# A change to a kernel

A Trainium2 kernel in Tile for eight cores. Each change is traced through the code before it is run; then its result is given, and at the end why.

## The reference

~~~python
import math
import jax, jax.numpy as jnp
from jax import lax
import numpy as np
D_MODEL = 2048
BATCH = 1
SEQ = 256
DEPTH = 1
CHUNK = 64
Q_BLOCK = 128
FOX_HEADS = 8
FOX_HEAD_DIM = 128
DIFF_HEADS = 8
DIFF_QK_DIM = 64
DIFF_HEAD_DIM = 2 * DIFF_QK_DIM
ROPE_DIM = DIFF_QK_DIM // 4
ROPE_THETA = 500000.0
D_FF = 5504
CONV_WIDTH = 3
EPS = 1e-6
NEG_INF = -1e30
FOX_W = FOX_HEADS * FOX_HEAD_DIM
DIFF_W = DIFF_HEADS * DIFF_HEAD_DIM
MIX_W = FOX_W + DIFF_W
IN_COLS = 3 * FOX_W + FOX_HEADS + 3 * DIFF_W
kernel_name = "hybrid_fox_diffattn_convffn"
def rms_norm(x, g):
    xf = x.astype(jnp.float32)
    y = xf * lax.rsqrt(jnp.mean(xf * xf, axis=-1, keepdims=True) + EPS)
    return (y * g.astype(jnp.float32)).astype(x.dtype)
def partial_rope(x, cos, sin):
    half = ROPE_DIM // 2
    xr, xp = x[..., :ROPE_DIM], x[..., ROPE_DIM:]
    x1, x2 = xr[..., :half], xr[..., half:]
    c = cos[None, :, None, None, :].astype(x.dtype)
    s = sin[None, :, None, None, :].astype(x.dtype)
    rot = jnp.concatenate([x1 * c - x2 * s, x2 * c + x1 * s], axis=-1)
    return jnp.concatenate([rot, xp], axis=-1)
def mixer_layer(x, norm1_g, w_in, b_forget, fox_q_g, fox_k_g, diff_q_g, diff_k_g,
                lam_q1, lam_k1, lam_q2, lam_k2, diff_subln_g, w_out, layer_idx):
    B, S, _ = x.shape
    nb = S // Q_BLOCK
    lambda_init = 0.8 - 0.6 * math.exp(-0.3 * layer_idx)
    h = rms_norm(x, norm1_g)
    proj = h @ w_in
    cuts = [FOX_W, 2 * FOX_W, 3 * FOX_W, 3 * FOX_W + FOX_HEADS,
            3 * FOX_W + FOX_HEADS + DIFF_W, 3 * FOX_W + FOX_HEADS + 2 * DIFF_W]
    fq, fk, fv, flog, dq, dk, dv = jnp.split(proj, cuts, axis=-1)
    pos = jnp.arange(S, dtype=jnp.int32)
    fq = rms_norm(fq.reshape(B, S, FOX_HEADS, FOX_HEAD_DIM), fox_q_g)
    fk = rms_norm(fk.reshape(B, S, FOX_HEADS, FOX_HEAD_DIM), fox_k_g)
    fv = fv.reshape(B, S, FOX_HEADS, FOX_HEAD_DIM)
    log_f = jax.nn.log_sigmoid(flog.astype(jnp.float32) + b_forget.astype(jnp.float32))
    c = jnp.cumsum(log_f, axis=1)
    fq_blk = fq.reshape(B, nb, Q_BLOCK, FOX_HEADS, FOX_HEAD_DIM).transpose(1, 0, 3, 2, 4)
    cq_blk = c.reshape(B, nb, Q_BLOCK, FOX_HEADS).transpose(1, 0, 3, 2)
    fk_h = fk.transpose(0, 2, 1, 3)
    fv_h = fv.transpose(0, 2, 1, 3)
    ck = c.transpose(0, 2, 1)
    inv_freq = ROPE_THETA ** (-jnp.arange(0, ROPE_DIM, 2, dtype=jnp.float32) / ROPE_DIM)
    ang = pos.astype(jnp.float32)[:, None] * inv_freq[None, :]
    cos, sin = jnp.cos(ang), jnp.sin(ang)
    dq = partial_rope(rms_norm(dq.reshape(B, S, DIFF_HEADS, 2, DIFF_QK_DIM), diff_q_g), cos, sin)
    dk = partial_rope(rms_norm(dk.reshape(B, S, DIFF_HEADS, 2, DIFF_QK_DIM), diff_k_g), cos, sin)
    dv_h = dv.reshape(B, S, DIFF_HEADS, DIFF_HEAD_DIM).transpose(0, 2, 1, 3)
    dq_blk = dq.reshape(B, nb, Q_BLOCK, DIFF_HEADS, 2, DIFF_QK_DIM).transpose(1, 0, 3, 4, 2, 5)
    dk_h = dk.transpose(0, 2, 3, 1, 4)
    lam = (jnp.exp(jnp.sum(lam_q1.astype(jnp.float32) * lam_k1.astype(jnp.float32)))
           - jnp.exp(jnp.sum(lam_q2.astype(jnp.float32) * lam_k2.astype(jnp.float32)))
           + lambda_init)
    qpos_blk = pos.reshape(nb, Q_BLOCK)
    fox_scale = FOX_HEAD_DIM ** -0.5
    diff_scale = DIFF_QK_DIM ** -0.5
    def attend_block(args):
        fq_b, cq_b, dq_b, qpos = args
        s_f = jnp.einsum('bhqd,bhkd->bhqk', fq_b, fk_h).astype(jnp.float32) * fox_scale
        s_f = s_f + cq_b[..., :, None] - ck[..., None, :]
        frame_mask = pos[None, :] <= qpos[:, None]
        p_f = jax.nn.softmax(jnp.where(frame_mask, s_f, NEG_INF), axis=-1)
        o_f = jnp.einsum('bhqk,bhkd->bhqd', p_f.astype(fv_h.dtype), fv_h)
        s_d = jnp.einsum('bhcqd,bhckd->bhcqk', dq_b, dk_h).astype(jnp.float32) * diff_scale
        chunk_mask = (pos[None, :] // CHUNK) <= (qpos[:, None] // CHUNK)
        p_d = jax.nn.softmax(jnp.where(chunk_mask, s_d, NEG_INF), axis=-1)
        a_d = p_d[:, :, 0] - lam * p_d[:, :, 1]
        o_d = jnp.einsum('bhqk,bhkd->bhqd', a_d.astype(dv_h.dtype), dv_h)
        o_d = rms_norm(o_d, diff_subln_g) * (1.0 - lambda_init)
        return o_f, o_d
    o_f, o_d = lax.map(attend_block, (fq_blk, cq_blk, dq_blk, qpos_blk))
    o_f = o_f.transpose(1, 0, 3, 2, 4).reshape(B, S, FOX_W)
    o_d = o_d.transpose(1, 0, 3, 2, 4).reshape(B, S, DIFF_W)
    mixed = jnp.concatenate([o_f, o_d], axis=-1)
    return x + mixed @ w_out
def conv_ffn(x, norm2_g, w_up, conv_w, conv_b, w_down):
    h = rms_norm(x, norm2_g)
    u = h @ w_up
    u = lax.conv_general_dilated(
        u, conv_w[:, None, :].astype(u.dtype), window_strides=(1,),
        padding=[(CONV_WIDTH - 1, 0)], dimension_numbers=('NWC', 'WIO', 'NWC'),
        feature_group_count=2 * D_FF) + conv_b
    gate, val = jnp.split(u, 2, axis=-1)
    return x + (jax.nn.silu(gate) * val) @ w_down
def setup_float32(seed: int = 0) -> dict:
    key = jax.random.key(0)
    ks = jax.random.split(key, 20)
    f32 = jnp.float32
    nrm = lambda k, shape, s: jax.random.normal(k, shape, f32) * s
    gain = lambda k, shape: 1.0 + 0.02 * jax.random.normal(k, shape, f32)
    return {
        "x": jax.random.normal(ks[0], (BATCH, SEQ, D_MODEL), f32),
        "norm1_g": gain(ks[1], (DEPTH, D_MODEL)),
        "w_in": nrm(ks[2], (DEPTH, D_MODEL, IN_COLS), D_MODEL ** -0.5),
        "b_forget": 3.0 + 0.5 * jax.random.normal(ks[3], (DEPTH, FOX_HEADS), f32),
        "fox_q_g": gain(ks[4], (DEPTH, FOX_HEAD_DIM)),
        "fox_k_g": gain(ks[5], (DEPTH, FOX_HEAD_DIM)),
        "diff_q_g": gain(ks[6], (DEPTH, DIFF_QK_DIM)),
        "diff_k_g": gain(ks[7], (DEPTH, DIFF_QK_DIM)),
        "lam_q1": nrm(ks[8], (DEPTH, DIFF_QK_DIM), 0.1),
        "lam_k1": nrm(ks[9], (DEPTH, DIFF_QK_DIM), 0.1),
        "lam_q2": nrm(ks[10], (DEPTH, DIFF_QK_DIM), 0.1),
        "lam_k2": nrm(ks[11], (DEPTH, DIFF_QK_DIM), 0.1),
        "diff_subln_g": gain(ks[12], (DEPTH, DIFF_HEAD_DIM)),
        "w_out": nrm(ks[13], (DEPTH, MIX_W, D_MODEL), MIX_W ** -0.5),
        "norm2_g": gain(ks[14], (DEPTH, D_MODEL)),
        "w_up": nrm(ks[15], (DEPTH, D_MODEL, 2 * D_FF), D_MODEL ** -0.5),
        "conv_w": nrm(ks[16], (DEPTH, CONV_WIDTH, 2 * D_FF), CONV_WIDTH ** -0.5),
        "conv_b": nrm(ks[17], (DEPTH, 2 * D_FF), 0.02),
        "w_down": nrm(ks[18], (DEPTH, D_FF, D_MODEL), D_FF ** -0.5),
    }
def reference_float32(x, norm1_g, w_in, b_forget, fox_q_g, fox_k_g, diff_q_g, diff_k_g,
              lam_q1, lam_k1, lam_q2, lam_k2, diff_subln_g, w_out, norm2_g,
              w_up, conv_w, conv_b, w_down):
    for l in range(DEPTH):
        x = mixer_layer(x, norm1_g[l], w_in[l], b_forget[l], fox_q_g[l], fox_k_g[l],
                        diff_q_g[l], diff_k_g[l], lam_q1[l], lam_k1[l], lam_q2[l],
                        lam_k2[l], diff_subln_g[l], w_out[l], l)
        x = conv_ffn(x, norm2_g[l], w_up[l], conv_w[l], conv_b[l], w_down[l])
    return x
_drawn_inputs = setup_float32
def setup_float32(seed=0):
    import zlib
    import numpy as np
    out = dict(_drawn_inputs(seed))
    spreads = {}
    factors = {'norm1_g': 2.754,
     'fox_q_g': 8.0,
     'fox_k_g': 8.0,
     'diff_q_g': 4.749,
     'diff_k_g': 5.14,
     'lam_k1': 8.0,
     'lam_q2': 8.0,
     'diff_subln_g': 5.8,
     'norm2_g': 4.179,
     'conv_b': 4.385}
    for name, (base, spread) in spreads.items():
        noise = np.random.default_rng([zlib.crc32(name.encode()), seed]).standard_normal(out[name].shape)
        drawn = base * np.exp(spread * noise) if base else spread * noise
        out[name] = __import__('jax').numpy.asarray(drawn.astype(out[name].dtype))
    for name, factor in factors.items():
        out[name] = (out[name] * factor).astype(out[name].dtype)
    return out
def setup_inputs():
    return {k: jnp.asarray(v).astype(jnp.bfloat16) for k, v in setup_float32(0).items()}
def reference(**inputs):
    out = reference_float32(**{k: v.astype(jnp.float32) for k, v in inputs.items()})
    return jax.tree.map(lambda v: v.astype(jnp.bfloat16), out)
~~~

## The kernel

This version passes the check below.

~~~python
import numpy as np
import ml_dtypes
import concourse.bass as bass
from concourse import mybir
F32 = mybir.dt.float32
BF = mybir.dt.bfloat16
HF = mybir.dt.float16
ALU = mybir.AluOpType
ACTF = mybir.ActivationFunctionType
AX = mybir.AxisListType
ET = mybir.EngineType
GROUP = [list(range(8))]
EPS = 1e-6
S8 = ("core_a", "core_b", "hbm")
def input_shard_spec():
    return {
        "w_out": (None, None, S8),
        "w_down": (None, None, S8),
        "norm2_g": (None, S8),
        "norm1_g": (None, S8),
        "x": (None, None, S8),
    }
NF = 48
GATES = (13, 15, 16)
def _tables():
    cf = np.zeros((2, 128, NF), np.float32)
    cb = np.zeros((2, 128, 256), np.float32)
    p = np.arange(128)
    inv = 500000.0 ** (-np.arange(0, 16, 2, dtype=np.float32) / np.float32(16))
    for t in range(2):
        fox = 1.0 if t == 0 else 0.0
        nm = np.zeros(128) if t == 0 else ((p % 64) < 16).astype(np.float32)
        cf[t, :, 0] = fox
        cf[t, :, 1] = 1 - fox
        cf[t, :, 2] = fox * 128 ** -0.5
        cf[t, :, 3] = (1 - fox) * 64 ** -0.5
        cf[t, :, 4] = 1.0 if t == 0 else (p < 64)
        cf[t, :, 5] = 0.0 if t == 0 else (p >= 64)
        cf[t, :, 6] = (1 / 128 if t == 0 else 1 / 64) ** 0.5
        cf[t, :, 7] = EPS
        cf[t, :, 8] = nm
        cf[t, :, 9] = 1 - nm
        cf[t, :, 10] = -0.5 * (1 - fox)
        cf[t, :, 11] = 1.0
        for b in range(2):
            ang = (p + 128 * b).astype(np.float32)[:, None] * inv[None, :]
            cf[t, :, 16 + 16 * b : 24 + 16 * b] = np.cos(ang) if t else 1.0
            cf[t, :, 24 + 16 * b : 32 + 16 * b] = np.sin(ang) if t else 0.0
        cf[t, :, 12] = -fox
        ok = (p[None, :] <= p[:, None]) if t == 0 else ((p[None, :] // 64) <= (p[:, None] // 64))
        m = np.where(ok, 0.0, -1e30)
        cb[t, :, 0:128] = m
        cb[t, :, 128:256] = -fox * (p[:, None] <= p[None, :])
    return cf, cb.astype(ml_dtypes.bfloat16), np.eye(128, dtype=ml_dtypes.bfloat16), np.eye(128, dtype=np.float16)
def _pb(ap, n):
    return ap[0:1, :].broadcast_to([128, n])
def kernel(tc, ins, outs):
    nc = tc.nc
    V, A, P, T, SP = nc.vector, nc.scalar, nc.gpsimd, nc.tensor, nc.sync
    x, w_in, w_out = ins["x"], ins["w_in"], ins["w_out"]
    w_up, w_down, out = ins["w_up"], ins["w_down"], outs[0]
    cf_np, cb_np, id_np, idh_np = _tables()
    cf_d = nc.inline_tensor(cf_np, name="cfconst")
    cb_d = nc.inline_tensor(cb_np, name="cbconst")
    id_d = nc.inline_tensor(id_np, name="idconst")
    idh_d = nc.inline_tensor(idh_np, name="idhconst")
    def rsq(dst, src, eps, scale=-0.5):
        A.activation(dst, src, ACTF.Ln, bias=eps)
        return A.activation(dst, dst, ACTF.Exp, scale=scale)
    def sync_after(inst, prev):
        tc.add_manual_dep(inst, prev.name, mybir.DependencyInfo(mybir.DependencyClass.Sync, mybir.DependencyReason.DATA), reason="pace")
    with tc.sbuf_pool(name="sb", bufs=1) as sb, tc.tile_pool(name="ps", bufs=2, space=bass.MemoryType.PSUM) as ps:
        def st(shape, dt, name):
            return sb.tile(shape, dt, name=name)
        def pst(shape, dt, tag):
            return ps.tile(shape, dt, tag=tag, name="ps" + tag, bufs={"v": 1, "x": 1}.get(tag, 2))
        ident = st([128, 128], BF, "ident")
        identh = st([128, 128], HF, "identh")
        g1r = st([2, 128], BF, "g1r")
        g2r = st([2, 128], BF, "g2r")
        xo = st([128, 2, 256], BF, "xo")
        SP.dma_start(out=xo[:], in_=x[0].rearrange("(b p) c -> p b c", p=128))
        A.dma_start(out=ident[:], in_=id_d[:, :])
        A.dma_start(out=g1r[:], in_=ins["norm1_g"][0, :].rearrange("(k p) -> k p", p=128))
        A.dma_start(out=identh[:], in_=idh_d[:, :])
        prow = st([1, 640], BF, "prow")
        for nm, o, n in [("fox_q_g", 0, 128), ("fox_k_g", 128, 128), ("diff_q_g", 256, 64), ("diff_k_g", 320, 64)]:
            P.dma_start(out=prow[:, o : o + n], in_=ins[nm][0:1, :])
        wo = st([128, 16, 256], BF, "wo")
        def ldo(c):
            return wo[:, 4 * c : 4 * c + 4], w_out[0, 512 * c : 512 * c + 512, :].rearrange("(k p) c -> p k c", p=128)
        o_, i_ = ldo(0)
        SP.dma_start(out=o_, in_=i_)
        wq = sb.tile([128, 16, 512], BF, name="wq", tag="wq")
        wv = st([128, 16, 256], BF, "wv")
        wz = st([128, 16, 2], BF, "wz")
        cf = st([128, NF], F32, "cf")
        cb = st([128, 256], BF, "cb")
        pid = SP.partition_id()
        ty = pid // 4
        jj = pid % 4
        qoff = ty * 3080 + jj * 256
        goff = pid * 688
        hold = {}
        def wsl(k0, kn, off, n):
            return w_in[0, k0 * 128 : (k0 + kn) * 128, bass.ds(off, n)].rearrange("(k p) c -> p k c", p=128)
        def ldw(k0, kn, j):
            dst = wq[:, k0 : k0 + kn, 256 * j : 256 * j + 256] if j < 2 else wv[:, k0 : k0 + kn, :]
            return SP.dma_start(out=dst, in_=wsl(k0, kn, qoff + 1024 * j, 256))
        sp_order = tc.manual_schedule(engines={ET.SP})
        sp_order.__enter__()
        SP.dma_start(out=cf[:], in_=cf_d[bass.ds(ty, 1), :, :].rearrange("a p f -> (a p) f"))
        ldw(0, 4, 0)
        ldw(0, 4, 1)
        hold["x"] = ldw(4, 4, 0)
        ldw(4, 4, 1)
        for c in range(2, 4):
            ldw(4 * c, 4, 0)
            ldw(4 * c, 4, 1)
        SP.dma_start(out=wz[:], in_=wsl(0, 16, jj * 2 + 3072, 2))
        bfr = st([128, 2], BF, "bfr")
        SP.dma_start(out=bfr[:], in_=_pb(ins["b_forget"][:, bass.ds(jj * 2, 2)], 2))
        ldw(0, 8, 2)
        SP.dma_start(out=cb[:], in_=cb_d[bass.ds(ty, 1), :, :].rearrange("a p f -> (a p) f"))
        ldw(8, 8, 2)
        cvr = st([11, 4, 128], BF, "cvr")
        V.memset(cvr[:], 0.0)
        pace = []
        def paced(out_, in_, depth=3):
            i = SP.dma_start(out=out_, in_=in_)
            if len(pace) >= depth:
                sync_after(_ins(i), _ins(pace[-depth]))
            pace.append(i)
            return i
        for c in range(1, 4):
            paced(*ldo(c))
        wu = st([128, 16, 1376], BF, "wu")
        def ldu(c0, c1):
            for g in range(2):
                for c in range(4):
                    paced(wu[:, 4 * c : 4 * c + 4, 688 * g + c0 : 688 * g + c1],
                          w_up[0, 512 * c : 512 * c + 512, bass.ds(goff + 5504 * g + c0, c1 - c0)].rearrange("(k p) c -> p k c", p=128))
        ldu(0, 256)
        for g in range(2):
            o = goff + 5504 * g
            SP.dma_start(out=cvr[5 * g : 5 * g + 5, 0:3, :], in_=ins["conv_w"][0, :, bass.ds(o, 640)].rearrange("j (i p) -> i j p", p=128))
            SP.dma_start(out=cvr[5 * g : 5 * g + 5, 3, :], in_=ins["conv_b"][0, bass.ds(o, 640)].rearrange("(i p) -> i p", p=128))
            SP.dma_start(out=cvr[10:11, 0:3, 64 * g : 64 * g + 48], in_=ins["conv_w"][0:1, :, bass.ds(o + 640, 48)])
            SP.dma_start(out=cvr[10:11, 3, 64 * g : 64 * g + 48], in_=ins["conv_b"][0:1, bass.ds(o + 640, 48)])
        ldu(256, 512)
        ldu(512, 688)
        wd = st([128, 8, 6, 256], BF, "wd")
        for r in range(8):
            paced(wd[:, r, 0:5], w_down[0, r * 688 : r * 688 + 640, :].rearrange("(k p) c -> p k c", p=128), 2)
        paced(wd[0:48, :, 5, :], w_down[0].rearrange("(r q) c -> q r c", q=688)[640:688], 2)
        sp_order.__exit__(None, None, None)
        subr = st([128, 1], BF, "subr")
        def small_loads(gate):
            def pd(**kw):
                sync_after(_ins(P.dma_start(**kw)), gate)
            for nm, o, n in [("lam_q1", 384, 64), ("lam_k1", 448, 64), ("lam_q2", 512, 64), ("lam_k2", 576, 64)]:
                pd(out=prow[:, o : o + n], in_=ins[nm][0:1, :])
            pd(out=subr[:], in_=ins["diff_subln_g"][0, :].rearrange("(p o) -> p o", o=1))
            pd(out=g2r[:], in_=ins["norm2_g"][0, :].rearrange("(k p) -> k p", p=128))
            P.memset(vb[:, :, :, 0:2], 0.0)
            P.memset(wl[:, :, 48:64], 0.0)
            for b in range(2):
                P.memset(act[b][2][:], 0.0)
        A.preload_act_table_set("natural_log_exp_and_others")
        fl, dl, ffs, dds, m0, m1, ssc, epc, nmc, omc, mhd, one, nfx = (cf[:, i : i + 1] for i in range(13))
        onesb = st([128, 128], BF, "onesb")
        V.memset(onesb[:], 1.0)
        onef = st([1, 1], F32, "onef")
        V.memset(onef[:], 1.0)
        vcur = []
        def warm(n):
            if not vcur:
                vcur.append(pst([128, 512], F32, "v"))
            for _ in range(n):
                T.matmul(vcur[-1][:, 256:512], wrm[:, 0:128], wrm[:], start=(len(vcur) == 1), stop=(len(vcur) == 1), skip_group_check=True)
        gt = st([128, 4], F32, "gt")
        wrm = st([128, 256], BF, "wrm")
        V.memset(wrm[:], 0.0)
        junk = st([128, 256], BF, "junk")
        ssp = st([128, 2], F32, "ssp")
        sxa = st([128, 8, 2], F32, "sxa")
        ssx = st([128, 2], F32, "ssx")
        r1 = st([128, 2], F32, "r1")
        epr = st([128, 2], F32, "epr")
        epe = st([128, 1], F32, "epe")
        V.memset(epe[:], EPS)
        cco = st([128, 2], F32, "cco")
        V.memset(cco[:], 1.0)
        xTb = st([128, 8, 2, 2, 128], HF, "xT")
        xTo = st([128, 2, 2, 128], HF, "xTo")
        G = st([128, 2, 128], F32, "G")
        gcol = st([128, 4], F32, "gcol")
        CC = st([128, 2, 2, 16], HF, "CC")
        SS = st([128, 2, 2, 16], HF, "SS")
        Gr = st([128, 2, 16], F32, "Gr")
        gsub = st([128, 1], F32, "gsub")
        U = st([128, 128], F32, "U")
        kT = st([128, 2, 256], HF, "kT")
        vS = st([128, 2, 256], HF, "vS")
        lf = st([128, 2, 2], F32, "lf")
        Ms = [st([128, 8, 2, 128], HF, f"M{b}") for b in range(2)]
        Xs = [[st([128, 8, 128], HF, f"X{b}{h}") for h in range(2)] for b in range(2)]
        x1 = [st([128, 2, 128], HF, f"x1{b}") for b in range(2)]
        R2 = [st([128, 128], F32, f"R2{b}") for b in range(2)]
        vb = st([128, 6, 2, 258], BF, "vb")
        cvf = st([128, 4, 11], F32, "cvf")
        wl = st([128, 16, 112], BF, "wl")
        act = [[st([128, 2, 128], BF, f"act{b}{g}") for g in range(3)] for b in range(2)]
        ATw = sb.tile([128, 4, 8, 2, 128], BF, name="ATw", tag="wq")
        ATx = [st([128, 8, 2, 128], BF, f"ATx{g}") for g in range(2)]
        AT = [[ATw[:, g] for g in range(3)], [ATw[:, 3], ATx[0][:], ATx[1][:]]]
        fs = [st([128, 256], BF, f"fs{b}") for b in range(2)]
        fax = st([128, 2, 2048], BF, "fax")
        def gather(dst, src, stream, pat="R p f -> S p R f"):
            with tc.collective(replica_groups=GROUP, shared_outs=[dst[:]], sems=1, stream=stream) as cc:
                inc = cc.remote_dma_broadcast_einops(dst[:], src, remote_sem=cc.sems[0], repeat=pat)
                cc.wait_inc(cc.sems[0], inc, acquire=[dst[:]])
        def xown(b):
            pt = pst([128, 2, 128], BF, "t")
            for k in range(2):
                T.transpose(pt[:, k], xo[:, b, k * 128 : (k + 1) * 128], ident[:])
            i = V.tensor_tensor(xTo[:, b], pt[:], gt[:, 0:2].unsqueeze(2).broadcast_to([128, 2, 128]), ALU.mult)
            if b:
                gather(xTb, xTo[:], "xt", "R p b h f -> S p R b h f")
            return i
        def ssq():
            for b in range(2):
                A.activation(junk[:], xo[:, b], ACTF.Square, scale=2048 ** -0.5, accum_out=ssp[:, b : b + 1])
            gather(sxa, ssp[:], "ssx")
        def ssqfin():
            V.tensor_reduce(ssx[:], sxa[:].rearrange("p r b -> p b r"), AX.X, ALU.add)
            rsq(r1[:], ssx[:], epe[:])
            V.tensor_scalar(epr[:], ssx[:], EPS, EPS, ALU.add, ALU.mult)
        def xT(b, k):
            return xTb[:, k // 2, b, k % 2]
        qks = [pst([128, 512], F32, "a") for _ in range(2)]
        def qkp(b, k0, k1):
            for k in range(k0, k1):
                T.matmul(qks[b][:], xT(b, k), wq[:, k], start=(k == 0), stop=(k == 15))
        def gains():
            pg = pst([128, 384], F32, "s")
            T.matmul(pg[:], onesb[0:1, :], prow[:, 0:384], start=True, stop=True)
            for j in range(2):
                s_f, s_d = (ffs, dds) if j == 0 else (fl, dl)
                V.tensor_scalar(G[:, j].rearrange("p (a b) -> p a b", a=2), pg[:, 256 + 64 * j : 320 + 64 * j].unsqueeze(1).broadcast_to([128, 2, 64]), s_d, None, ALU.mult)
                V.scalar_tensor_tensor(G[:, j], pg[:, 128 * j : 128 * j + 128], s_f, G[:, j], ALU.mult, ALU.add)
            V.tensor_scalar(Gr[:], G[:, :, 0:16], dl, fl, ALU.mult, ALU.add)
            for b in range(2):
                cs = cf[:, 16 + 16 * b : 24 + 16 * b].unsqueeze(1).broadcast_to([128, 2, 8])
                sn = cf[:, 24 + 16 * b : 32 + 16 * b].unsqueeze(1).broadcast_to([128, 2, 8])
                for hh in range(2):
                    P.tensor_tensor(CC[:, b, :, 8 * hh : 8 * hh + 8], Gr[:, :, 8 * hh : 8 * hh + 8], cs, ALU.mult)
                    P.tensor_tensor(SS[:, b, :, 8 * hh : 8 * hh + 8], Gr[:, :, 8 * hh : 8 * hh + 8], sn, ALU.mult)
        def gains_p():
            P.tensor_copy(out=U[:], in_=cb[:, 128:256])
            P.tensor_scalar(gsub[:], subr[:], 0.8, dl, ALU.mult, ALU.mult)
            P.tensor_scalar(gsub[:], gsub[:], fl, None, ALU.add)
        def gains_col():
            pt = pst([128, 2], F32, "s")
            for j in range(2):
                T.matmul(pt[:, j : j + 1], G[0:1, j], onef[:], start=(j == 0), stop=True, skip_group_check=True)
            V.tensor_scalar(gcol[:, 0:2], pt[:], omc, nmc, ALU.mult, ALU.add)
            V.tensor_scalar(gcol[:, 2:3], gcol[:, 0:1], m0, None, ALU.mult)
            V.tensor_scalar(gcol[:, 3:4], gcol[:, 0:1], m1, None, ALU.mult)
        ls = st([128, 4], F32, "ls")
        lp = st([128, 2, 64], F32, "lp")
        nl = st([128, 1], F32, "nl")
        def lam_a():
            pl = pst([128, 4, 64], F32, "s")
            T.matmul(pl[:], onesb[0:1, :], prow[:, 384:640].rearrange("p (a b) -> p a b", a=4), start=True, stop=True)
            V.tensor_copy(out=lp[:], in_=pl[:, 0:4:2])
            V.tensor_tensor(lp[:], lp[:], pl[:, 1:4:2], ALU.mult)
            V.tensor_reduce(ls[:, 0:2], lp[:], AX.X, ALU.add)
        def lam_b():
            A.activation(ls[:, 2:4], ls[:, 0:2], ACTF.Exp)
        def lam_c():
            V.scalar_tensor_tensor(nl[:], ls[:, 3:4], -0.2, ls[:, 2:3], ALU.add, ALU.subtract)
            V.tensor_scalar(cco[:, 1:2], nl[:], dl, None, ALU.mult)
        class Blk:
            pass
        B_ = [Blk(), Blk()]
        for b in range(2):
            z = B_[b]
            z.sq = st([128, 512], F32, f"sq{b}")
            z.ss = st([128, 8], F32, f"ss{b}")
            z.se = st([128, 8], F32, f"se{b}")
            z.y = st([128, 512], HF, f"y{b}")
            z.t1 = st([128, 2, 4, 16], HF, f"t1{b}")
            z.t2 = st([128, 2, 4, 16], HF, f"t2{b}")
            z.z = st([128, 2], F32, f"z{b}")
            z.za = st([128, 2], F32, f"za{b}")
            z.qm = st([128, 2, 2, 128], HF, f"qm{b}")
            z.pr = st([128, 2, 2, 128 * (b + 1)], HF, f"pr{b}")
            z.mx = st([128, 4], F32, f"mx{b}")
            z.sm = st([128, 4], F32, f"sm{b}")
            z.dg = st([128, 4, 128], HF, f"dg{b}")
            z.aT = st([128, 2, b + 1, 128], HF, f"aT{b}")
            z.so = st([128, 2, 128], BF, f"so{b}")
            z.rs = st([128, 2, 128], F32, f"rs{b}")
            z.mo = st([128, 2, 128], HF, f"mo{b}")
            z.xg = st([128, 2, 128], HF, f"xg{b}")
            z.sx = st([128, 2, 128], BF, f"sx{b}")
            z.srow = st([1, 128], BF, f"srow{b}")
            z.sall = st([1, 8, 128], BF, f"sall{b}")
            z.s = [None, None]
            z.o = [None, None]
            z.xp = [None, None]
        def sq_act(b):
            z = B_[b]
            for j in range(2):
                js = slice(256 * j, 256 * j + 256)
                A.activation(z.sq[:, js], qks[b][:, js], ACTF.Square, scale=ssc)
        def sq_red(b, j0=0, j1=2):
            z = B_[b]
            for j in range(j0, j1):
                js = slice(256 * j, 256 * j + 256)
                V.tensor_reduce(z.ss[:, 4 * j : 4 * j + 4], z.sq[:, js].rearrange("p (g d) -> p g d", d=64), AX.X, ALU.add)
            if j1 < 2:
                return
            sv, sev = (t[:].rearrange("p (g c) -> p g c", c=2) for t in (z.ss, z.se))
            for c in range(2):
                V.scalar_tensor_tensor(sev[:, :, c], sv[:, :, 1 - c], fl, sv[:, :, c], ALU.mult, ALU.add)
        def ses(b):
            rsq(B_[b].se[:], B_[b].se[:], epr[:, b : b + 1])
        def ynorm(b, part=None):
            z = B_[b]
            if part != 1:
                for j in range(2):
                    js = slice(256 * j, 256 * j + 256)
                    V.tensor_tensor(z.y[:, js].rearrange("p (g d) -> p g d", d=64), qks[b][:, js].rearrange("p (g d) -> p g d", d=64),
                                    z.se[:, 4 * j : 4 * j + 4].unsqueeze(2).broadcast_to([128, 4, 64]), ALU.mult)
            if part != 0:
                yv = z.y[:].rearrange("p (j g d) -> p j g d", j=2, d=64)
                bc = lambda t: t[:, b].unsqueeze(2).broadcast_to([128, 2, 4, 16])
                V.tensor_tensor(z.t1[:], yv[:, :, :, 0:16], bc(CC), ALU.mult)
                V.tensor_tensor(z.t2[:], yv[:, :, :, 0:16], bc(SS), ALU.mult)
                V.tensor_tensor(yv[:, :, :, 0:8], z.t1[:, :, :, 0:8], z.t2[:, :, :, 8:16], ALU.subtract)
                V.tensor_tensor(yv[:, :, :, 8:16], z.t1[:, :, :, 8:16], z.t2[:, :, :, 0:8], ALU.add)
        pvs = [None, None]
        def vp(b, k0, k1):
            if k0 == 0:
                pvs[b] = pst([128, 512], F32, "v")
                vcur.append(pvs[b])
            for k in range(k0, k1):
                T.matmul(pvs[b][:, 0:256], xT(b, k), wv[:, k], start=(k == 0), stop=(k == 15), skip_group_check=True)
        def vcopy(b):
            A.activation(vS[:, b], pvs[b][:, 0:256], ACTF.Copy, scale=r1[:, b : b + 1])
        def zp(b):
            z = B_[b]
            z.pz = pst([128, 2], F32, "x")
            for k in range(16):
                T.matmul(z.pz[:], xT(b, k), wz[:, k], start=(k == 0), stop=(k == 15))
        def zv(b):
            z = B_[b]
            V.scalar_tensor_tensor(z.z[:], z.pz[:], r1[:, b : b + 1], bfr[:], ALU.mult, ALU.add)
            V.scalar_tensor_tensor(z.za[:], z.z[:], -1.0, z.z[:], ALU.mult, ALU.min)
        def za(b):
            z = B_[b]
            A.activation(z.za[:], z.za[:], ACTF.Exp)
            A.activation(z.za[:], z.za[:], ACTF.Ln, bias=one)
        def zf(b):
            z = B_[b]
            V.scalar_tensor_tensor(lf[:, b], z.z[:], 0.0, z.za[:], ALU.min, ALU.subtract)
        def ytr(b):
            z = B_[b]
            z.ptk = pst([128, 2, 128], HF, "t")
            z.ptq = pst([128, 2, 128], HF, "t")
            for i in (2, 3, 0, 1):
                T.transpose((z.ptk if i > 1 else z.ptq)[:, i % 2], z.y[:, i * 128 : (i + 1) * 128], identh[:])
        def qkm(b):
            z = B_[b]
            if b:
                V.tensor_scalar(kT[:, :, b * 128 : (b + 1) * 128], z.ptk[:], gcol[:, 1:2], None, ALU.mult)
            else:
                A.activation(kT[:, :, b * 128 : (b + 1) * 128], z.ptk[:], ACTF.Copy, scale=gcol[:, 1:2])
            V.tensor_scalar(z.qm[:, 0], z.ptq[:], gcol[:, 2:3], None, ALU.mult)
            V.tensor_scalar(z.qm[:, 1], z.ptq[:], gcol[:, 3:4], None, ALU.mult)
        def scores(b, h):
            z = B_[b]
            kn = 128 * (b + 1)
            s = z.s[h] = pst([128, 2, kn], F32, "sa"[b])
            T.matmul(s[:, 0, 0:128], lf[:, 0, h : h + 1].broadcast_to([128, 128]), U[:], start=True, stop=False, skip_group_check=True)
            if b:
                T.matmul(s[:, 0, 128:256], lf[:, 0, h : h + 1].broadcast_to([128, 128]), nfx.broadcast_to([128, 128]), start=False, stop=False, skip_group_check=True)
                T.matmul(s[:, 0, 128:256], lf[:, 1, h : h + 1].broadcast_to([128, 128]), U[:], start=False, stop=False, skip_group_check=True)
            for c in range(2):
                T.matmul(s[:, c], z.qm[:, c, h], kT[:, h, 0:kn], start=False, stop=False, skip_group_check=True)
            T.matmul(s[:, :, kn - 128 : kn], ident[:], cb[:, 0:128].unsqueeze(1).broadcast_to([128, 2, 128]), start=False, stop=True, skip_group_check=True)
        def smax(b, h):
            z = B_[b]
            V.tensor_reduce(z.mx[:, 2 * h : 2 * h + 2], z.s[h][:], AX.X, ALU.max, negate=True)
        def sexp(b, h):
            z = B_[b]
            for c in range(2):
                i = 2 * h + c
                A.activation(z.pr[:, h, c], z.s[h][:, c], ACTF.Exp, bias=z.mx[:, i : i + 1], accum_out=z.sm[:, i : i + 1])
        def sdiag(b, h):
            z = B_[b]
            hs = slice(2 * h, 2 * h + 2)
            V.reciprocal(z.sm[:, hs], z.sm[:, hs])
            V.tensor_scalar(z.dg[:, 2 * h], identh[:], z.sm[:, 2 * h : 2 * h + 1], None, ALU.mult)
            V.tensor_scalar(z.dg[:, 2 * h + 1], identh[:], z.sm[:, 2 * h + 1 : 2 * h + 2], cco[:, 1:2], ALU.mult, ALU.mult)
        def pam(b, h):
            z = B_[b]
            z.pa = pst([128, b + 1, 128], F32, "x")
            for kb in range(b + 1):
                for c in range(2):
                    T.matmul(z.pa[:, kb], z.pr[:, h, c, kb * 128 : (kb + 1) * 128], z.dg[:, 2 * h + c], start=(c == 0), stop=(c == 1), skip_group_check=True)
            A.activation(z.aT[:, h], z.pa[:], ACTF.Copy)
        def av(b, h):
            z = B_[b]
            z.o[h] = pst([128, 128], F32, "s")
            for kb in range(b + 1):
                T.matmul(z.o[h][:], vS[:, kb, h * 128 : (h + 1) * 128], z.aT[:, h, kb], start=(kb == 0), stop=(kb == b))
            A.activation(z.so[:, h], z.o[h][:], ACTF.Square, scale=128 ** -0.5)
        def pnm(b, h):
            z = B_[b]
            z.pn = getattr(z, "pn", [None, None])
            z.pn[h] = pst([128, 128], F32, "t")
            T.matmul(z.pn[h][:], onesb[:], z.so[:, h], start=True, stop=True)
            A.activation(z.rs[:, h], z.pn[h][:], ACTF.Ln, bias=epc)
        def pnf(b, h):
            z = B_[b]
            A.activation(z.rs[:, h], z.rs[:, h], ACTF.Exp, scale=mhd)
            gate = V.scalar_tensor_tensor(z.mo[:, h], z.o[h][:], gsub[:], z.rs[:, h], ALU.mult, ALU.mult)
            if h and not b:
                sync_after(_ins(pace[GATES[0]]), _ins(gate))
            if h:
                gather(Ms[b], z.mo[:], f"m{b}", "R p h f -> S p R h f")
        def op_half(b, kk, h):
            z = B_[b]
            cs = slice(kk * 128, (kk + 1) * 128)
            if h == 0:
                z.xp[kk] = pst([128, 128], F32, "xs"[kk])
                T.matmul(z.xp[kk][:], xo[:, b, cs], ident[:], start=True, stop=False)
            for r in range(8):
                T.matmul(z.xp[kk][:], wo[:, 2 * r + h, cs], Ms[b][:, r, h], start=False, stop=(h == 1 and r == 7))
        def op_x(b, kk):
            z = B_[b]
            gate = V.tensor_scalar(z.xg[:, kk], z.xp[kk][:], gt[:, 2 + kk : 3 + kk], None, ALU.mult)
            if kk and not b:
                sync_after(_ins(pace[GATES[1]]), _ins(gate))
            gather(Xs[b][kk], z.xg[:, kk], f"x{b}{kk}")
        def op_a(b, kk):
            z = B_[b]
            A.activation(z.sx[:, kk], z.xp[kk][:], ACTF.Square, scale=2048 ** -0.5)
            A.activation(x1[b][:, kk], z.xp[kk][:], ACTF.Copy)
        def op_sum(b):
            z = B_[b]
            sp_ = pst([1, 128], F32, "t")
            for kk in range(2):
                T.matmul(sp_[:], onesb[:, 0:1], z.sx[:, kk], start=(kk == 0), stop=(kk == 1))
            gate = A.activation(z.srow[:], sp_[:], ACTF.Copy)
            if not b:
                sync_after(_ins(pace[GATES[2]]), _ins(gate))
            gather(z.sall, z.srow[:], f"s{b}")
        def op_r2(b):
            rp = pst([128, 128], F32, "t")
            for r in range(8):
                T.matmul(rp[:], onesb[0:1, :], B_[b].sall[:, r], start=(r == 0), stop=(r == 7))
            rsq(R2[b][:], rp[:], epc)
        us = {}
        uc = [0]
        def up_mm(b, i, g, j0=0, j1=16):
            key = (b, i)
            if key not in us:
                uc[0] += 1
                us[key] = pst([128, 2, 128], F32, "aav"[uc[0] % 3])
            u = us[key]
            M = 128 if i < 5 else 112
            for j in range(j0, j1):
                k = 2 * (j % 8) + j // 8
                w = wl[:, k] if i == 5 else wu[:, k, 688 * g + i * 128 : 688 * g + i * 128 + 128]
                T.matmul(u[0:M, g], w, Xs[b][j // 8][:, j % 8], start=(j == 0 and g == 0), stop=(j == 15), skip_group_check=True)
        c3s = {}
        def conv(b, i):
            u = us[b, i]
            t0 = 2 + b * 128
            if i < 5:
                V.tensor_tensor(vb[:, i, :, t0 : t0 + 128], u[:], R2[b][:].unsqueeze(1).broadcast_to([128, 2, 128]), ALU.mult)
                parts = [(vb[:, i, g], i + 5 * g, 128) for g in range(2)]
            else:
                V.tensor_tensor(vb[0:112, 5, 0, t0 : t0 + 128], u[0:112, 0], R2[b][0:112], ALU.mult)
                parts = [(vb[0:112, 5, 0], 10, 112)]
            c1s, c2s, c3 = [], [], []
            for src, ci, M in parts:
                c1 = sb.tile([128, 128], F32, name="c1", bufs=4)
                A.activation(c1[0:M], src[:, t0 : t0 + 128], ACTF.Identity, scale=cvf[0:M, 2, ci : ci + 1], bias=cvf[0:M, 3, ci : ci + 1])
                c1s.append(c1)
            flush_mul()
            for (src, ci, M), c1 in zip(parts, c1s):
                c2 = sb.tile([128, 128], F32, name="c2", bufs=4)
                V.scalar_tensor_tensor(c2[0:M], src[:, t0 - 1 : t0 + 127], cvf[0:M, 1, ci : ci + 1], c1[0:M], ALU.mult, ALU.add)
                c2s.append(c2)
            for (src, ci, M), c2 in zip(parts, c2s):
                c = sb.tile([128, 128], BF, name="c3", bufs=16)
                V.scalar_tensor_tensor(c[0:M], src[:, t0 - 2 : t0 + 126], cvf[0:M, 0, ci : ci + 1], c2[0:M], ALU.mult, ALU.add)
                c3.append(c)
            c3s[b, i] = c3
        muls = []
        def flush_mul():
            while muls:
                muls.pop(0)()
        def glu(b, i, send=False):
            dst = act[b][i // 2][:, i % 2]
            sg = sb.tile([128, 128], BF, name="sg", bufs=4)
            if i < 5:
                cg, cv_ = c3s[b, i]
                A.activation(sg[:], cg[:], ACTF.Silu)
                mul = lambda: V.tensor_tensor(dst, sg[:], cv_[:], ALU.mult)
            else:
                (cg,) = c3s[b, i]
                vl = sb.tile([128, 128], BF, name="vl", bufs=2)
                A.activation(sg[0:48], cg[0:48], ACTF.Silu)
                A.activation(vl[0:48], cg[64:112], ACTF.Copy)
                mul = lambda: V.tensor_tensor(dst[0:48], sg[0:48], vl[0:48], ALU.mult)
            def fin():
                mul()
                if send:
                    send_act(b, i // 2)
            muls.append(fin)
        def send_act(b, g):
            gather(AT[b][g], act[b][g][:], f"a{b}{g}", "R p n f -> S p R n f")
        def down(b, gorder):
            halves = [(0, 256)] if b == 0 else [(0, 128), (128, 256)]
            for hi, (c0, c1) in enumerate(halves):
                d = pst([128, c1 - c0], F32, "s")
                for kk in range(c0 // 128, c1 // 128):
                    T.matmul(d[:, kk * 128 - c0 : (kk + 1) * 128 - c0], x1[b][:, kk], identh[:], start=(kk * 128 == c0), stop=False, skip_group_check=True)
                for gi, g in enumerate(gorder):
                    for n in range(2):
                        i = 2 * g + n
                        K = 128 if i < 5 else 48
                        for r in range(8):
                            T.matmul(d[:], AT[b][g][0:K, r, n], wd[0:K, r, i, c0:c1], start=False, stop=(gi == 2 and n == 1 and r == 7), skip_group_check=True)
                V.tensor_copy(out=fs[b][:, c0:c1], in_=d[:])
                fa = fax[:, b].rearrange("p (r f) -> p r f", r=8)
                gather(fa[:, :, c0:c1], fs[b][:, c0:c1], f"f{b}{hi}")
            SP.dma_start(out=out[0, b * 128 : (b + 1) * 128, :], in_=fax[:, b])
        def prep_conv():
            pt = pst([128, 4, 12], BF, "t")
            for j in range(4):
                T.transpose(pt[:, j, 0:11], cvr[:, j], ident[0:11, 0:11])
            V.tensor_copy(out=cvf[:], in_=pt[:, :, 0:11])
        def prep_wl():
            V.tensor_copy(out=wl[:, :, 0:48], in_=wu[:, :, 640:688])
            V.tensor_copy(out=wl[:, :, 64:112], in_=wu[:, :, 1328:1376])
        with tc.manual_schedule(engines={ET.PE, ET.Activation, ET.DVE}):
            warm(8)
            pt = pst([128, 2], BF, "t")
            T.transpose(pt[:], g1r[:], ident[0:2, 0:2])
            V.tensor_copy(out=gt[:, 0:2], in_=pt[:])
            xown(0)
            i = xown(1)
            sync_after(_ins(hold["x"]), _ins(i))
            ssq()
            warm(17)
            gains()
            small_loads(_ins(i))
            gains_p()
            warm(1)
            qkp(0, 0, 4)
            ssqfin()
            qkp(1, 0, 4)
            gains_col()
            qkp(0, 4, 8)
            qkp(1, 4, 8)
            qkp(0, 8, 12)
            qkp(1, 8, 10)
            lam_a()
            lam_b()
            lam_c()
            qkp(0, 12, 16)
            sq_act(0)
            sq_red(0)
            qkp(1, 10, 16)
            zp(0)
            ses(0)
            zv(0)
            za(0)
            ynorm(0, 0)
            sq_act(1)
            ynorm(0, 1)
            zf(0)
            vp(0, 0, 8)
            warm(10)
            ytr(0)
            sq_red(1, 0, 1)
            qkm(0)
            vp(0, 8, 11)
            scores(0, 0)
            scores(0, 1)
            vp(0, 11, 16)
            zp(1)
            sq_red(1, 1, 2)
            ses(1)
            smax(0, 0)
            sexp(0, 0)
            smax(0, 1)
            sexp(0, 1)
            zv(1)
            vcopy(0)
            sdiag(0, 0)
            warm(8)
            pam(0, 0)
            sdiag(0, 1)
            ynorm(1, 0)
            vp(1, 0, 2)
            pam(0, 1)
            av(0, 0)
            av(0, 1)
            vp(1, 2, 6)
            pnm(0, 0)
            pnm(0, 1)
            ynorm(1, 1)
            pnf(0, 0)
            pnf(0, 1)
            vp(1, 6, 10)
            pt = pst([128, 2], BF, "t")
            T.transpose(pt[:], g2r[:], ident[0:2, 0:2])
            V.tensor_copy(out=gt[:, 2:4], in_=pt[:])
            za(1)
            zf(1)
            ytr(1)
            qkm(1)
            vp(1, 10, 16)
            vcopy(1)
            prep_conv()
            scores(1, 0)
            scores(1, 1)
            smax(1, 0)
            sexp(1, 0)
            smax(1, 1)
            sexp(1, 1)
            op_half(0, 0, 0)
            op_half(0, 0, 1)
            op_x(0, 0)
            op_half(0, 1, 0)
            op_half(0, 1, 1)
            op_a(0, 0)
            sdiag(1, 0)
            op_x(0, 1)
            op_a(0, 1)
            pam(1, 0)
            op_sum(0)
            sdiag(1, 1)
            up_mm(0, 0, 0, 0, 8)
            pam(1, 1)
            up_mm(0, 0, 1, 0, 8)
            av(1, 0)
            av(1, 1)
            up_mm(0, 0, 0, 8, 16)
            pnm(1, 0)
            pnm(1, 1)
            up_mm(0, 0, 1, 8, 16)
            pnf(1, 0)
            pnf(1, 1)
            op_r2(0)
            up_mm(0, 1, 0)
            conv(0, 0)
            up_mm(0, 1, 1)
            conv(0, 1)
            op_half(1, 0, 0)
            op_half(1, 0, 1)
            op_x(1, 0)
            op_half(1, 1, 0)
            op_half(1, 1, 1)
            op_x(1, 1)
            op_a(1, 0)
            op_a(1, 1)
            up_mm(0, 2, 0)
            op_sum(1)
            up_mm(0, 2, 1)
            conv(0, 2)
            up_mm(1, 0, 0)
            op_r2(1)
            up_mm(1, 0, 1)
            glu(0, 0)
            glu(0, 1, True)
            conv(1, 0)
            glu(0, 2)
            glu(1, 0)
            for b, i in ((1, 1), (0, 3), (1, 2), (1, 3), (0, 5), (0, 4), (1, 5), (1, 4)):
                up_mm(b, i, 0)
                if i < 5:
                    up_mm(b, i, 1)
                conv(b, i)
                glu(b, i, i in (1, 3, 4))
                if (b, i) == (1, 2):
                    prep_wl()
            flush_mul()
            down(0, [0, 1, 2])
            down(1, [0, 1, 2])
def _ins(i):
    return i.ins if hasattr(i, "ins") else i
~~~

## The check

Each version is built for the chip and then run in the instruction-level simulator with its race detector on. The run must end, and the outputs must be finite and agree with the reference within bounds. A version can fail by a data race, a semaphore race, a deadlock, NaN or inf, wrong values, a read of memory that it has not written, or a refusal by the build. The simulator fills memory that was never written with NaN and refuses most reads of bytes that still belong to an earlier tile. Tile gives a tile its slot at its first write; tiles of one tag take their slots in the order in which the code first writes them, while other ready work may be reordered; a deadlock over slots is found when the kernel is built. The race detector takes semaphore waits and drains, with what follows from them, as order. Queue order serves between TensorE's matmuls and transposes, except in the row-tile case below; on another engine it does not order a compute instruction's write after an earlier compute instruction's read, whatever the distance. It also counts as data races, when nothing orders them, two engines on one PSUM bank and 32-partition quadrant, reads included; two matmuls from different row tiles of one tiling mode into one bank and quadrant; and two Pool instructions in which different Q7 cores both read or both write the same 16 partitions, the cores being counted from each operand's start partition. A wait on an engine's compute instruction covers its earlier compute instructions. Most reads of SBUF or PSUM bytes last written under another tensor's name are refused, padding included.

## Change 1, to the kernel above

~~~diff
--- before.py
+++ after.py
@@ -150,9 +150,11 @@
         ldu(256, 512)
         ldu(512, 688)
         wd = st([128, 8, 6, 256], BF, "wd")
+        V.memset(wd[32:64, 0:8:2, 5, :], 0.0)
         for r in range(8):
             paced(wd[:, r, 0:5], w_down[0, r * 688 : r * 688 + 640, :].rearrange("(k p) c -> p k c", p=128), 2)
-        paced(wd[0:48, :, 5, :], w_down[0].rearrange("(r q) c -> q r c", q=688)[640:688], 2)
+        for o in range(2):
+            paced(wd[64 * o : 64 * o + 48, 0:8:2, 5, :], w_down[0].rearrange("(r q) c -> q r c", q=688)[640:688, o::2], 2)
         sp_order.__exit__(None, None, None)
         subr = st([128, 1], BF, "subr")
         def small_loads(gate):
@@ -290,8 +292,8 @@
             z.ss = st([128, 8], F32, f"ss{b}")
             z.se = st([128, 8], F32, f"se{b}")
             z.y = st([128, 512], HF, f"y{b}")
-            z.t1 = st([128, 2, 4, 16], HF, f"t1{b}")
-            z.t2 = st([128, 2, 4, 16], HF, f"t2{b}")
+            z.t1 = st([128, 2, 4, 16], F32, f"t1{b}")
+            z.t2 = st([128, 2, 4, 16], F32, f"t2{b}")
             z.z = st([128, 2], F32, f"z{b}")
             z.za = st([128, 2], F32, f"za{b}")
             z.qm = st([128, 2, 2, 128], HF, f"qm{b}")
@@ -308,7 +310,6 @@
             z.srow = st([1, 128], BF, f"srow{b}")
             z.sall = st([1, 8, 128], BF, f"sall{b}")
             z.s = [None, None]
-            z.o = [None, None]
             z.xp = [None, None]
         def sq_act(b):
             z = B_[b]
@@ -327,20 +328,22 @@
                 V.scalar_tensor_tensor(sev[:, :, c], sv[:, :, 1 - c], fl, sv[:, :, c], ALU.mult, ALU.add)
         def ses(b):
             rsq(B_[b].se[:], B_[b].se[:], epr[:, b : b + 1])
-        def ynorm(b, part=None):
-            z = B_[b]
-            if part != 1:
-                for j in range(2):
-                    js = slice(256 * j, 256 * j + 256)
-                    V.tensor_tensor(z.y[:, js].rearrange("p (g d) -> p g d", d=64), qks[b][:, js].rearrange("p (g d) -> p g d", d=64),
-                                    z.se[:, 4 * j : 4 * j + 4].unsqueeze(2).broadcast_to([128, 4, 64]), ALU.mult)
-            if part != 0:
-                yv = z.y[:].rearrange("p (j g d) -> p j g d", j=2, d=64)
-                bc = lambda t: t[:, b].unsqueeze(2).broadcast_to([128, 2, 4, 16])
-                V.tensor_tensor(z.t1[:], yv[:, :, :, 0:16], bc(CC), ALU.mult)
-                V.tensor_tensor(z.t2[:], yv[:, :, :, 0:16], bc(SS), ALU.mult)
-                V.tensor_tensor(yv[:, :, :, 0:8], z.t1[:, :, :, 0:8], z.t2[:, :, :, 8:16], ALU.subtract)
-                V.tensor_tensor(yv[:, :, :, 8:16], z.t1[:, :, :, 8:16], z.t2[:, :, :, 0:8], ALU.add)
+        def qkv4(b):
+            return qks[b][:].rearrange("p (j g d) -> p j g d", j=2, d=64)
+        def rope(b):
+            z = B_[b]
+            q = qkv4(b)
+            bc = lambda t: t[:, b].unsqueeze(2).broadcast_to([128, 2, 4, 16])
+            V.tensor_tensor(z.t1[:], q[:, :, :, 0:16], bc(CC), ALU.mult)
+            V.tensor_tensor(z.t2[:], q[:, :, :, 0:16], bc(SS), ALU.mult)
+            V.tensor_tensor(z.t1[:, :, :, 0:8], z.t1[:, :, :, 0:8], z.t2[:, :, :, 8:16], ALU.subtract)
+            V.tensor_tensor(z.t1[:, :, :, 8:16], z.t1[:, :, :, 8:16], z.t2[:, :, :, 0:8], ALU.add)
+        def ynorm(b):
+            z = B_[b]
+            yv = z.y[:].rearrange("p (j g d) -> p j g d", j=2, d=64)
+            se = z.se[:].rearrange("p (j g) -> p j g", j=2).unsqueeze(3)
+            V.tensor_tensor(yv[:, :, :, 16:64], qkv4(b)[:, :, :, 16:64], se.broadcast_to([128, 2, 4, 48]), ALU.mult)
+            V.tensor_tensor(yv[:, :, :, 0:16], z.t1[:], se.broadcast_to([128, 2, 4, 16]), ALU.mult)
         pvs = [None, None]
         def vp(b, k0, k1):
             if k0 == 0:
@@ -407,31 +410,29 @@
             V.tensor_scalar(z.dg[:, 2 * h + 1], identh[:], z.sm[:, 2 * h + 1 : 2 * h + 2], cco[:, 1:2], ALU.mult, ALU.mult)
         def pam(b, h):
             z = B_[b]
-            z.pa = pst([128, b + 1, 128], F32, "x")
+            if h == 0:
+                z.pa = pst([128, 2, b + 1, 128], F32, "x")
             for kb in range(b + 1):
                 for c in range(2):
-                    T.matmul(z.pa[:, kb], z.pr[:, h, c, kb * 128 : (kb + 1) * 128], z.dg[:, 2 * h + c], start=(c == 0), stop=(c == 1), skip_group_check=True)
-            A.activation(z.aT[:, h], z.pa[:], ACTF.Copy)
+                    T.matmul(z.pa[:, h, kb], z.pr[:, h, c, kb * 128 : (kb + 1) * 128], z.dg[:, 2 * h + c], start=(h == 0 and kb == 0 and c == 0), stop=(c == 1), skip_group_check=True)
+            A.activation(z.aT[:, h], z.pa[:, h], ACTF.Copy)
         def av(b, h):
             z = B_[b]
-            z.o[h] = pst([128, 128], F32, "s")
+            if h == 0:
+                z.o = pst([128, 2, 128], F32, "s")
             for kb in range(b + 1):
-                T.matmul(z.o[h][:], vS[:, kb, h * 128 : (h + 1) * 128], z.aT[:, h, kb], start=(kb == 0), stop=(kb == b))
-            A.activation(z.so[:, h], z.o[h][:], ACTF.Square, scale=128 ** -0.5)
-        def pnm(b, h):
-            z = B_[b]
-            z.pn = getattr(z, "pn", [None, None])
-            z.pn[h] = pst([128, 128], F32, "t")
-            T.matmul(z.pn[h][:], onesb[:], z.so[:, h], start=True, stop=True)
-            A.activation(z.rs[:, h], z.pn[h][:], ACTF.Ln, bias=epc)
-        def pnf(b, h):
-            z = B_[b]
-            A.activation(z.rs[:, h], z.rs[:, h], ACTF.Exp, scale=mhd)
-            gate = V.scalar_tensor_tensor(z.mo[:, h], z.o[h][:], gsub[:], z.rs[:, h], ALU.mult, ALU.mult)
-            if h and not b:
+                T.matmul(z.o[:, h], vS[:, kb, h * 128 : (h + 1) * 128], z.aT[:, h, kb], start=(h == 0 and kb == 0), stop=(kb == b), skip_group_check=True)
+            if h:
+                A.activation(z.so[:], z.o[:], ACTF.Square, scale=128 ** -0.5)
+        def pnm(b):
+            z = B_[b]
+            pn = pst([128, 2, 128], F32, "t")
+            T.matmul(pn[:], onesb[:], z.so[:], start=True, stop=True)
+            rsq(z.rs[:], pn[:], epc, mhd)
+            gate = V.scalar_tensor_tensor(z.mo[:], z.o[:], gsub[:], z.rs[:], ALU.mult, ALU.mult)
+            if not b:
                 sync_after(_ins(pace[GATES[0]]), _ins(gate))
-            if h:
-                gather(Ms[b], z.mo[:], f"m{b}", "R p h f -> S p R h f")
+            gather(Ms[b], z.mo[:], f"m{b}", "R p h f -> S p R h f")
         def op_half(b, kk, h):
             z = B_[b]
             cs = slice(kk * 128, (kk + 1) * 128)
@@ -516,9 +517,12 @@
             else:
                 (cg,) = c3s[b, i]
                 vl = sb.tile([128, 128], BF, name="vl", bufs=2)
+                A.activation(sg[64:112], cg[0:48], ACTF.Silu)
                 A.activation(sg[0:48], cg[0:48], ACTF.Silu)
                 A.activation(vl[0:48], cg[64:112], ACTF.Copy)
-                mul = lambda: V.tensor_tensor(dst[0:48], sg[0:48], vl[0:48], ALU.mult)
+                def mul():
+                    V.tensor_tensor(dst[64:112], sg[64:112], cg[64:112], ALU.mult)
+                    V.tensor_tensor(dst[0:48], sg[0:48], vl[0:48], ALU.mult)
             def fin():
                 mul()
                 if send:
@@ -535,9 +539,11 @@
                 for gi, g in enumerate(gorder):
                     for n in range(2):
                         i = 2 * g + n
-                        K = 128 if i < 5 else 48
-                        for r in range(8):
-                            T.matmul(d[:], AT[b][g][0:K, r, n], wd[0:K, r, i, c0:c1], start=False, stop=(gi == 2 and n == 1 and r == 7), skip_group_check=True)
+                        K = 128 if i < 5 else 112
+                        if i == 5 and hi == 0:
+                            V.tensor_copy(out=AT[b][g][64:112, 0:8:2, n], in_=AT[b][g][64:112, 1:8:2, n])
+                        for r in range(0, 8, 1 if i < 5 else 2):
+                            T.matmul(d[:], AT[b][g][0:K, r, n], wd[0:K, r, i, c0:c1], start=False, stop=(gi == 2 and n == 1 and r == 6), skip_group_check=True)
                 V.tensor_copy(out=fs[b][:, c0:c1], in_=d[:])
                 fa = fax[:, b].rearrange("p (r f) -> p r f", r=8)
                 gather(fa[:, :, c0:c1], fs[b][:, c0:c1], f"f{b}{hi}")
@@ -577,18 +583,18 @@
             lam_c()
             qkp(0, 12, 16)
             sq_act(0)
-            sq_red(0)
-            qkp(1, 10, 16)
             zp(0)
-            ses(0)
             zv(0)
             za(0)
-            ynorm(0, 0)
+            zf(0)
+            qkp(1, 10, 16)
+            sq_red(0)
+            ses(0)
+            rope(0)
+            ynorm(0)
             sq_act(1)
-            ynorm(0, 1)
-            zf(0)
             vp(0, 0, 8)
-            warm(10)
+            warm(8)
             ytr(0)
             sq_red(1, 0, 1)
             qkm(0)
@@ -597,69 +603,64 @@
             scores(0, 1)
             vp(0, 11, 16)
             zp(1)
-            sq_red(1, 1, 2)
-            ses(1)
+            warm(6)
             smax(0, 0)
             sexp(0, 0)
             smax(0, 1)
             sexp(0, 1)
-            zv(1)
             vcopy(0)
+            sq_red(1, 1, 2)
             sdiag(0, 0)
-            warm(8)
             pam(0, 0)
             sdiag(0, 1)
-            ynorm(1, 0)
+            zv(1)
+            ses(1)
+            rope(1)
             vp(1, 0, 2)
             pam(0, 1)
             av(0, 0)
             av(0, 1)
             vp(1, 2, 6)
-            pnm(0, 0)
-            pnm(0, 1)
-            ynorm(1, 1)
-            pnf(0, 0)
-            pnf(0, 1)
-            vp(1, 6, 10)
+            pnm(0)
+            ynorm(1)
             pt = pst([128, 2], BF, "t")
             T.transpose(pt[:], g2r[:], ident[0:2, 0:2])
             V.tensor_copy(out=gt[:, 2:4], in_=pt[:])
+            vp(1, 6, 12)
             za(1)
             zf(1)
             ytr(1)
             qkm(1)
-            vp(1, 10, 16)
+            vp(1, 12, 16)
+            warm(6)
             vcopy(1)
-            prep_conv()
             scores(1, 0)
-            scores(1, 1)
             smax(1, 0)
             sexp(1, 0)
-            smax(1, 1)
-            sexp(1, 1)
             op_half(0, 0, 0)
             op_half(0, 0, 1)
             op_x(0, 0)
             op_half(0, 1, 0)
             op_half(0, 1, 1)
+            op_x(0, 1)
+            scores(1, 1)
             op_a(0, 0)
+            op_a(0, 1)
+            smax(1, 1)
+            sexp(1, 1)
             sdiag(1, 0)
-            op_x(0, 1)
-            op_a(0, 1)
+            op_sum(0)
             pam(1, 0)
-            op_sum(0)
             sdiag(1, 1)
             up_mm(0, 0, 0, 0, 8)
+            up_mm(0, 0, 1, 0, 8)
             pam(1, 1)
-            up_mm(0, 0, 1, 0, 8)
+            prep_conv()
             av(1, 0)
             av(1, 1)
             up_mm(0, 0, 0, 8, 16)
-            pnm(1, 0)
-            pnm(1, 1)
+            pnm(1)
             up_mm(0, 0, 1, 8, 16)
-            pnf(1, 0)
-            pnf(1, 1)
             op_r2(0)
             up_mm(0, 1, 0)
             conv(0, 0)
@@ -691,7 +692,7 @@
                     up_mm(b, i, 1)
                 conv(b, i)
                 glu(b, i, i in (1, 3, 4))
-                if (b, i) == (1, 2):
+                if (b, i) == (0, 3):
                     prep_wl()
             flush_mul()
             down(0, [0, 1, 2])
~~~

### Trace

1. Hunks in order.
 - `wd`: a DVE memset of `wd[32:64, 0:8:2, 5, :]`; two tail DMAs replace one.
 - `t1`, `t2` become F32.
 - `z.o` loses its list.
 - `ynorm` is split into `rope`, which reads `qks`, and `ynorm`.
 - `pam` and `av` use one bank for both heads (tags "x", "s"); `pnm` absorbs `pnf` (tag "t").
 - `glu` i=5 also writes partitions 64:112 of `act`.
 - `down` i=5 uses K=112 over even r, after a DVE copy inside `AT`.
 - The schedule is reordered; `prep_wl` moves to (0, 3).

2. `wd` tail. For o=0, `wd[0:48, 0:8:2, 5, :]` receives r = 0,2,4,6. For o=1, `wd[64:112, 0:8:2, 5, :]` receives r = 1,3,5,7 into slots 0,2,4,6. Both sides are 48 x 4 x 256. The matmul reads rows 0:112, so who writes rows 48:64? The memset covers 32:64; the o=0 DMA then overwrites 32:48, a write after write that Tile orders. Rows 48:64 are zero and rows 112:128 are not read. A start at partition 32 with 32 partitions stays in one quadrant.

3. Pacing indices. `pace` holds 3 from `ldo`, 8 from `ldu(0, 256)` (3 to 10), then 11 to 18. Gates 13, 15 and 16 lie in the second `ldu`, before the new entries, so their indices do not move. Pace 13 waits for the `gate` in `pnm(0)`, which needs `wq`, `wv` and small loads, all ahead of it on SP. No cycle arises.

4. Space. The growth is 4 x 256 = 1024 bytes. Main tiles: `wo` 8192, `wq`/`ATw` 16384, `wv` 8192, `wu` 44032, `wd` 24576, in all 101376. `xTb`, `Ms`, `Xs`, `ATx`, `fax` add 5 x 8192 = 40960. `vb`, `wl`, `act` add 12864, giving 155200. The two blocks take 28032, the conv and glu tiles 9728, small tiles about 15680. The sum is near 208640, against 208 KiB = 212992, which the Trainium skill's SBUF page gives as usable. It fits by about 4 KiB.

5. `rope` arithmetic. `t1` = q·CC and `t2` = q·SS over the first 16 columns of each group of 64. Then t1[0:8] = x1c − x2s and t1[8:16] = x2c + x1s. The second line reads t2[0:8], which nothing has altered. Multiplying by `se` afterwards commutes, since `se` is one scalar per group. `ynorm` writes columns 16:64 from PSUM and 0:16 from `t1`; together 64. One PSUM input per instruction is legal, and F32 intermediates remove a rounding.

6. `pam` bank. For b=1 the tile is 2 x 2 x 128 x 4 = 2048 bytes, exactly one bank. Does only one `start` suffice? The first matmul (h=0, kb=0, c=0) clears the bits for the bank. Every other region's c=0 finds clear bits and overwrites, and its c=1 adds. No later start wipes an open sum. The ACT read of h=0 and PE's write of h=1 share the bank; Tile serializes them.

7. Slot of tag "x" (one buffer). `pam(0, 0)` now stands before `zv(1)`, yet `pz` of block 1 is freed only by `zv(1)`. Is this a cycle? PE waits at `pam(0, 0)`. DVE continues: `smax(0, 0)`, `smax(0, 1)`, `sq_red(1, 1, 2)`, `sdiag(0, 0)`, `sdiag(0, 1)`, `zv(1)`. These need scores and `zp(1)`, both ahead of `pam(0, 0)` on PE, and ACT's `sq_act(1)`, `sexp(0, 0)`, `sexp(0, 1)`, which precede its `pam` copy. `zv(1)` needs nothing from `pam`, so the slot frees and PE proceeds. The wait costs time and forms no loop.

8. Other "x" turns: `op_half(0, 0, 0)` follows `pam(0, 1)`'s copy; `pam(1, 0)` needs `op_x(0, 0)` and `op_a(0, 0)`, both earlier on DVE and ACT.

9. Tag "s": `z.o` of block 0 follows `scores(0, 0)`, `xp[1]` follows `scores(0, 1)`. `z.o` of block 1 needs `pnm(0)`'s last DVE read, which is earlier. Tag "a": `scores(1, 0)` and `scores(1, 1)` need `ynorm(0)` and `ynorm(1)`, both earlier. Tag "t": `pn`, the `g2r` transpose, then `ytr(1)`; the `Ln` and the `gt` copy precede `qkm(1)`. `prep_conv` remains before `conv(0, 0)`, the first use of `cvf`.

10. Tag "v": `vp(1, 0, 2)` needs `vcopy(0)`, ahead of `pam(0, 0)`'s copy on ACT. The new `warm(6)` after `vp(1, 12, 16)` adds zero products into columns 256:512 of `pvs[1]`, whose bits the k=0 start cleared; `vcopy` reads 0:256 only.

11. `av` and `pnm`. h=0 kb=0 starts the bank and h=1 kb=0 overwrites on clear bits. The Square runs at h=1 over both heads, already written. `pn` is 1024 bytes with N=256. `rsq(..., epc, mhd)` does the same Ln and Exp as before.

12. `glu` i=5. `sg[64:112]` takes Silu of gate rows `cg[0:48]`; 48 partitions from 64 fit, and ACT already moves 64:112 to 0:48 for `vl`. The DVE product reads `sg[64:112]` and `cg[64:112]`, the same quadrant. `act[b][2]` keeps zeros in 48:64 from the memset. (b, 5)'s product is flushed before (b, 4)'s, which sends group 2.

13. `down`. The DVE copy moves odd slots' 64:112 to even slots, disjoint bytes, after the gather's acquire of the same tile. It runs once per b, at `hi == 0`. Rows 0:48 then carry even ranks and 64:112 odd ranks, matching step 2. Is the last stop right? r runs 0,2,4,6 and `r == 6` at i=5 closes it. The copy needs the `flush_mul` products that fill `act[b][2]`, which precede it on DVE, so no cross-core cycle appears.

14. `prep_wl` after (0, 3) still precedes (0, 5), the first reader of `wl`; its `wu` columns depend only on earlier gates.

15. Weighing: no fault was found. The riskiest new access is the K=112 read of `AT` and `wd`, closed by `V.memset(wd[32:64, 0:8:2, 5, :], 0.0)` and the in-place copy; the next risk is the "x" slot wait, closed by `zv(1)` being free of `pam`. The forecast is a pass.

Verdict before the run: it passes the check (chance of passing: 84 in 100).

### Result

The version passed the check.

## Why change 1 passed

A near version gave wrong values:

~~~text
AssertionError: relative error 1.033732e-01 > 2e-2
assert 0.10337316796228489 < 0.02
~~~

From that version to this one:

~~~diff
--- before.py
+++ after.py
@@ -151,4 +151,5 @@
         ldu(512, 688)
         wd = st([128, 8, 6, 256], BF, "wd")
+        V.memset(wd[32:64, 0:8:2, 5, :], 0.0)
         for r in range(8):
             paced(wd[:, r, 0:5], w_down[0, r * 688 : r * 688 + 640, :].rearrange("(k p) c -> p k c", p=128), 2)
@@ -166,5 +167,4 @@
             P.memset(vb[:, :, :, 0:2], 0.0)
             P.memset(wl[:, :, 48:64], 0.0)
-            P.memset(wd[32:64, 0:8:2, 5, :], 0.0)
             for b in range(2):
                 P.memset(act[b][2][:], 0.0)
@@ -624,20 +624,18 @@
             pnm(0)
             ynorm(1)
-            vp(1, 6, 10)
             pt = pst([128, 2], BF, "t")
             T.transpose(pt[:], g2r[:], ident[0:2, 0:2])
             V.tensor_copy(out=gt[:, 2:4], in_=pt[:])
+            vp(1, 6, 12)
             za(1)
             zf(1)
             ytr(1)
             qkm(1)
-            vp(1, 10, 16)
+            vp(1, 12, 16)
+            warm(6)
             vcopy(1)
             scores(1, 0)
-            scores(1, 1)
             smax(1, 0)
             sexp(1, 0)
-            smax(1, 1)
-            sexp(1, 1)
             op_half(0, 0, 0)
             op_half(0, 0, 1)
@@ -645,15 +643,18 @@
             op_half(0, 1, 0)
             op_half(0, 1, 1)
+            op_x(0, 1)
+            scores(1, 1)
             op_a(0, 0)
+            op_a(0, 1)
+            smax(1, 1)
+            sexp(1, 1)
             sdiag(1, 0)
-            op_x(0, 1)
-            op_a(0, 1)
+            op_sum(0)
             pam(1, 0)
-            op_sum(0)
             sdiag(1, 1)
             up_mm(0, 0, 0, 0, 8)
+            up_mm(0, 0, 1, 0, 8)
             pam(1, 1)
             prep_conv()
-            up_mm(0, 0, 1, 0, 8)
             av(1, 0)
             av(1, 1)
@@ -692,5 +693,5 @@
                 conv(b, i)
                 glu(b, i, i in (1, 3, 4))
-                if (b, i) == (1, 1):
+                if (b, i) == (0, 3):
                     prep_wl()
             flush_mul()
~~~

The easiest place to break was the padding of the K=112 tail product. `wd` rows 0:48 hold even ranks, rows 64:112 odd ranks, and rows 48:64 must be written with finite values, here zeros, because the K=112 product reads them too, though the activation rows they meet are zero. Zeroing starts at partition 32, so `wd[32:64, 0:8:2, 5, :]` overlaps rows 32:48, which the o=0 tail DMA must fill. Tile keeps two writes of the same bytes in traced order, so the one traced later wins. `V.memset(wd[32:64, 0:8:2, 5, :], 0.0)` stands before the tail `paced(wd[64 * o : 64 * o + 48, ...])` loads, so the weights land on top of the zeros.

The near version put `P.memset(wd[32:64, 0:8:2, 5, :], 0.0)` inside `small_loads`, which is called in the schedule, after those loads were traced. The memset therefore ran last and erased 16 weight rows in each of four slots. That is 64 of the 5504 rows of `w_down`, all finite zeros, and every dependency was properly ordered, so only the comparison caught it. Losing 64 of 5504 terms suggests an error near sqrt(64/5504) = 0.108 of the FFN term, in line with the reported 0.1034. No run isolates the memset from the schedule moves (not run), but those moves change no operand of the tail product. The deciding rule is Tile's program-order tracking together with the overlap visible in the code.

On a chip. No chip run of this version is shown, and a pass in the simulator leaves that open.

The trace in hindsight. The forecast was right. Step 2 decided it: it found that the memset and the o=0 load share rows 32:48, and it took the order from the code, load last. Step 13 matched the two halves of `AT` to the same layout, and step 7 showed `zv(1)` free of `pam`.

One statement is false. Step 3 says "small loads, all ahead of it on SP"; the loads in `small_loads` and the gain rows of `prow` are issued by `P.dma_start`, so on Pool. SP holds `wq`, `wv`, `wz`, `bfr`, `cf` and `cb` ahead of pace 13. The absence of a cycle stands, because no Pool instruction that the gate in `pnm(0)` needs reads or writes the target of a paced load.

The result settles the space doubt of step 4 and the slot waits of steps 7 to 10.

To carry over. When zero padding starts ahead of the gap and so overlaps rows that a load fills, check that the memset is traced before that load, following the call site of any helper that contains it and not the helper's definition.
